# A change to a kernel

A Trainium2 kernel in raw Bass. Each change is traced through the code before it is run; then its result is given, and at the end why.

## The inputs

From the reference program:

~~~python
D_MODEL = 1024
BATCH = 1
SEQ = 512
DEPTH = 1
DA_HEADS = 8
DA_HEAD_DIM = 64
DA_V_DIM = 2 * DA_HEAD_DIM
DA_QK_W = DA_HEADS * 2 * DA_HEAD_DIM
DA_V_W = DA_HEADS * DA_V_DIM
Q_BLOCK = 128
DIL_PAIRS = ((128, 1), (512, 4), (2048, 16))
DIL_HEADS_PER_GROUP = 4
DIL_HEADS = DIL_HEADS_PER_GROUP * len(DIL_PAIRS)
DIL_HEAD_DIM = 64
DIL_W = DIL_HEADS * DIL_HEAD_DIM
DIL_OUT_W = DIL_HEADS_PER_GROUP * DIL_HEAD_DIM
N_BRANCH = 2
IN_COLS = 2 * DA_QK_W + DA_V_W + 3 * DIL_W + N_BRANCH * D_MODEL
ROPE_THETA = 500000.0
ROT_DIM = 16
D_FF = 2816
EPS = 1e-6
NEG = -1e30
DEPTH_2 = 2
N_EVEN = (DEPTH_2 + 1) // 2
N_ODD = DEPTH_2 // 2
ROPE_THETA_2 = 10000.0
BLOCK = 128
A_HEADS = 8
A_KV_HEADS = 2
A_GROUP = A_HEADS // A_KV_HEADS
A_HEAD_DIM = D_MODEL // 16
A_WINDOW = 128
A_WIDTH = A_HEADS * A_HEAD_DIM
A_KV_WIDTH = A_KV_HEADS * A_HEAD_DIM
B_WIDTH = D_MODEL // 2
POOL_WINDOWS = (2, 4, 8, 16)
B_GROUPS = len(POOL_WINDOWS)
B_GROUP_DIM = B_WIDTH // B_GROUPS
C_HEADS = 8
def setup_inputs(seed=0):
    out = dict(first_inputs(seed))
    for name, value in second_inputs(seed + 1).items():
        if name != "x":
            out[name + "_2"] = value
    return out
def setup_inputs(seed=0):
    import zlib
    import numpy as np
    out = dict(_drawn_inputs(seed))
    spreads = {}
    factors = {'g_post_ffn2': 3.168,
     'e_norm_mix_2': 6.667,
     'e_sink_2': 8.0,
     'e_pool_scale_2': 7.427,
     'o_norm_mix_2': 3.296,
     'o_g_cq_2': 21.602,
     'o_g_ckv_2': 59.238,
     'o_conv_b_2': 51.587,
     'o_lru_ba_2': 200.0,
     'o_lru_bx_2': 200.0,
     'norm_mlp_2': 9.907,
     'final_norm_2': 23.114}
    for name, (base, spread) in spreads.items():
        noise = np.random.default_rng([zlib.crc32(name.encode()), seed]).standard_normal(out[name].shape)
        drawn = base * np.exp(spread * noise) if base else spread * noise
        out[name] = __import__('jax').numpy.asarray(drawn.astype(out[name].dtype))
    for name, factor in factors.items():
        out[name] = (out[name] * factor).astype(out[name].dtype)
    return out
~~~

## The kernel

This version passes the check below. Parts that the changes do not touch are left out, as marked.

~~~python
import concourse.bass as bass
from concourse import mybir
from contextlib import ExitStack
import numpy as np
S = 512
D = 1024
FF1 = 2816
FF2 = 4096
EPS = 1e-6
NEG = -1e30
COLS = ["g_pre_ffn1:8", "g_post_ffn1:8", "g_pre_mix:8", "g_post_mix:8", "g_pre_ffn2:8", "g_post_ffn2:8",
        "g_subln:1", "e_norm:8", "pool_scale:4", "o_norm:8", "g_cq:2", "g_ckv:1", "conv_w:16", "conv_b:4",
# ... lines 13 to 20 left out
def groups(n, most=8):
    out, k = [], 0
    while k < n:
        m = min(most, n - k)
# ... lines 25 to 32 stand in the diff
    def add(key, mat, k0, kts, c0, w):
        plan.append((key, mat, k0, kts, c0, w))
    def col(tag, mat, n, kt=8, k_from=0):
        for k0, m in groups(kt):
# ... lines 37 to 58 left out
    for kind, n in DILATED_ORDER:
# ... lines 60 to 76 left out
    for kind, n in EVEN_ORDER:
# ... lines 78 to 121 left out
        self.i, self.free, self.was = i, (), ()
class Ring:
    def __init__(self, slots, free=()):
        self.slots = [s if isinstance(s, Slot) else Slot(s) for s in slots]
        self.i = 0
        for s in self.slots:
            s.free = free or s.free
    def full(self):
        return all(s.free is None for s in self.slots)
    def take(self):
        n = len(self.slots)
        for _ in range(n):
            s = self.slots[self.i % n]
            self.i += 1
            if s.free is not None:
                s.was, s.free = s.free, None
                return s
        raise AssertionError("every buffer is in use")
class Tile:
    def __init__(self, slot, x, m, k0):
        self.slot, self.bank, self.was, self.x, self.m, self.k0, self.end = slot, slot.i, slot.was, x, m, k0, None
    def freed(self, *events):
        self.slot.free = events
def work_order():
# ... lines 146 to 151 left out
    G, SB, TB, MB = Ring(bank[0:6]), Ring(bank[2:6]), Ring(bank[6:7]), Ring(bank[7:8])
    T, FT, SSR, SMR = Ring(range(4)), Ring(range(2)), Ring(range(1)), Ring(range(8))
# ... lines 154 to 164 left out
    NW = 4
# ... lines 166 to 179 left out
    def feat(keys, x, ring=None, m=128, k_from=0):
        t = Tile((ring or G).take(), x, m, k_from)
        k = k_from
        for ci, key in enumerate(keys):
            c = opened(key)
            kts = plan[c][3]
            last = ci == len(keys) - 1
            if kts > 4:
                put("mm", t, c, 0, 4, k, last)
                yield
                put("mm", t, c, 4, kts, k + 4, last)
            else:
                put("mm", t, c, 0, kts, k, last)
            k += kts
            closed.add(c)
            t.end = ("used", c)
            yield
        return t
    def run(gen):
        while True:
            try:
                next(gen)
            except StopIteration as s:
                return s.value
# ... lines 204 to 266 left out
        s.slot.free = (("sums", norm),)
# ... lines 268 to 274 left out
        b.free = (("var", norm),)
        b = MB.take()
        put("spread", norm, b.i, b.was, ("sm", q.i), spare.i if norm[0] == "y" else None)
        q.free, spare.free = (("spread", norm),), ()
# ... lines 279 to 283 left out
    def post_norm(s, norm, after, nxt, hfree, natural=False):
# ... lines 285 to 303 left out
        b.free = (("post", (s, 7)),)
# ... lines 305 to 327 left out
    def gate(s, f, tg, tu, afree):
        q, u = T.take(), T.take()
        put("gate", s, f, tg.bank, tu.bank, q.i, u.i, tg.end, tu.end, (*q.was, *u.was), afree)
        tg.freed(("g_scaled", (s, f)))
        tu.freed(("u_scaled", (s, f)))
        u.free = (("gated", (s, f)),)
        q.free = (("v_lo", (s, f)),)
    def ffn(s, tag, nxt, natural, afree, yfree, extra):
        end = None
        after = [None] * 8
        sy = None
        for half in range(2):
# ... lines 340 to 349 stand in the diff
                gate(s, half * 11 + f, tg, tu, afree)
                f += 1
                next(extra, None)
            hfree = (tu.end,)
            if half:
                sy = Sum(("y", s))
            for n in range(8):
                t = run(feat([(tag + f"d{half}", n, k0) for k0, _ in groups(11)], ("v", s, half * 11)))
# ... lines 358 to 368 left out
            afree = (end,)
# ... lines 370 to 402 left out
    filler = {"gen": None}
    def fill(n):
        for _ in range(n):
            if filler["gen"] is None:
                return
            try:
                next(filler["gen"])
            except StopIteration:
                filler["gen"] = None
# ... lines 412 to 417 left out
    def pipeline(units, n1, n2, ahead=False, tp=2, av=3):
        live = [None] * (av + 1)
        owed = 0.0
# ... lines 421 to 449 left out
    def rounds(units, order):
        live, owed = [None] * 4, 0.0
        for unit in units + [None] * max(n for n, _ in order):
# ... lines 453 to 466 left out
    def turn(stage, u, slot, nb, dst, after):
        for c in range(0, nb, 4):
            m = min(4, nb - c)
            tb = TB.take()
            put("turn", stage, u, c, m, slot.i, tb.i, dst.i, after, tb.was, dst.was)
            tb.free = (("turned", (stage, u, c)),)
            if c + m == nb:
                slot.free = (("turn", (stage, u, c)),)
            yield
# ... lines 476 to 485 left out
    sx = Sum(("h", 0))
    for j in range(8):
        sx.add(("x", 0, j), *x_at[j])
# ... lines 489 to 495 stand in the diff
        for t0 in range(0, 4, some):
            ts = [Tile(G.take(), ("h", 1), 128, 0) for _ in range(some)]
            for c in range(nch):
# ... lines 499 to 517 left out
    def rope(kind, key, t, after, pool=True):
# ... lines 519 to 521 left out
        r.free = s.free = ((name, key),)
# ... lines 523 to 550 left out
    def diff_unit(h, i):
        u = (h, i)
        qs, ks = ensure(("qa", h, 0)), ensure(("ka", h, 0))
        es, r = [EB.take(), EB.take()], SMR.take()
# ... lines 555 to 564 left out
        r.free = es[1].free = (("soft", ("diff", u)),)
        yield
        et = T.take()
# ... lines 568 to 572 left out
        et.free = (("out", ("diff", u)),)
# ... lines 574 to 584 left out
        tb.free = (("oa_lo", h),)
        o.free = (("sub_turn", h),)
# ... lines 587 to 590 left out
    va_free = (("out", ("diff", (7, 3))), ("sub_sq", (7, 3)))
    share_banks(6)
    EB, ED = Ring(range(2), va_free), Ring(range(1), va_free)
    token_major("vd", 0, 4, 512, 0, va_free)
    token_major("vd", 1, 2, 256, 512, va_free)
    def gated_a(n, where, free):
        t = yield from feat([("ga", n, 0)], ("h", 1))
        put("gate_a", n, t.bank, where, (t.end, *free))
        t.freed(("ga_scaled", n))
        t = yield from feat([("pa", n, 0)], ("oa",))
        put("gate_pa", n, t.bank, where, (t.end,))
        t.freed(("pa_gated", n))
        yield
    early = [("mg", 0), ("mg", 1), ("ya", 6), ("ya", 7)]
    def stream_dil():
        for kind, n in DILATED_ORDER:
            if kind == "d":
# ... lines 608 to 614 stand in the diff
    def dil_unit(p, i):
        u = (p, i)
        qs = [ensure(("qd", 2 * g + p, 0)) for g in range(3)]
        ks = [ensure(("kd", 2 * g + p, 0)) for g in range(3)]
        es, r, bs = EB.take(), SMR.take(), [SB.take() for _ in range(4)]
        put("dil_score", u, [q.i for q in qs], [k.i for k in ks], [b.i for b in bs], r.i, es.i,
            [q.tok for q in qs], [k.tok for k in ks], [b.was for b in bs], r.was, es.was)
        if i == 3:
            for s in qs + ks:
                s.free = (("score", ("dil", u, 3)),)
        for n, b in enumerate(bs):
            b.free = (("masked", ("dil", u, n % 2, n // 2)),)
        yield
        put("dil_exp", u, es.i, r.i)
        yield
        put("dil_soft", u, es.i, r.i)
        r.free = (("soft", ("dil", u)),)
        yield
        et = ED.take()
        yield from turn("dil", u, es, 12, et, (("soft", ("dil", u)),))
        if i == 0:
            outs[p] = MB.take()
        out = outs[p]
        put("dil_out", u, et.i, out.i, out.was)
        et.free = (("out", ("dil", u)),)
        if i == 3:
            put("parts", ("od", p), out.i, (("out", ("dil", u)),), ())
# ... lines 642 to 652 stand in the diff
    fill(10 ** 6)
    share_banks(6)
    SB.slots, TB.slots = bank[2:6], bank[6:7]
    a_end = (("out", ("dil", (1, 3))), ("p_lo", ("od", 1)), ("p_hi", ("od", 1)))
    for n in range(8):
        if n < EARLY:
            where, s1 = early[n], None
        else:
            s1 = T.take()
            where = ("tmps", s1.i)
            run(gated_a(n, where, s1.was))
        t = run(feat([("gb", n, 0)], ("h", 1)))
        s2 = T.take()
# ... lines 666 to 670 left out
        s2.free = (("merged", n),)
# ... lines 672 to 675 left out
    after = []
# ... lines 677 to 686 left out
    guard = (end, *x_at[7])
    ET2, EB2 = Ring(range(2), guard), Ring(range(3), guard)
    put("even_in", guard)
    def window_means():
        mean = []
        def halves():
            for g, q in mean:
                put("parts", ("dl", g), ("tmps", q.i), (("w_sub", g),), guard)
                q.free = (("p_lo", ("dl", g)),)
            mean.clear()
        for kind, g in EVEN_ORDER[2:]:
            t = Tile(G.take(), ("h", 3), 128, 0)
            c = opened((kind, g, 0))
            for kk in range(0, 8, 2):
                put("mm", t, c, kk, kk + 2, kk, True)
                if kk < 6:
                    yield
                if kk == 2:
                    halves()
            closed.add(c)
            t.end = ("used", c)
            if kind == "eq":
                done[("e", g)] = rope(("qe", g), ("e", g), t, guard)
                yield
                continue
            q = T.take()
            put("window", g, t.bank, q.i, t.end, q.was)
            t.freed(("w_scaled", g))
            mean.append((g, q))
            yield
        halves()
        c = opened(("pool", 0, 0))
        for g in range(4):
            t = Tile(G.take(), ("dl",), 128, g)
            t.end = ("used", c) if g == 3 else ("pooled", g)
            put("mm1", t, c, g, g, g == 3)
            put("pool_out", g, t.bank, guard)
            t.freed(("p_hi", ("cat", 3, 4 + g)), ("p_lo", ("cat", 3, 4 + g)))
            yield
        closed.add(c)
        for n in range(8):
            t = yield from feat([("eo", n, 1)], ("cat", 3), k_from=4)
            put("resid", ("even", 1), n, t.bank, (t.end, *x_at[n]))
            t.freed(("x_dve", (("even", 1), n)))
            x_at[n] = (("x_dve", (("even", 1), n)),)
    tk, tv, t0, t1 = side_by_side(("h", 3), ("ek", 0, 0), ("ev", 0, 0), ("eq", 0, 0), ("eq", 1, 0))
# ... lines 733 to 738 stand in the diff
    put("scale_tables", 3, (("load", "c2"), ("load", "s2")))
    done[("e", 4)] = rope(("qe", 4), ("e", 4), tk, guard, False)
    done[("e", 0)] = rope(("qe", 0), ("e", 0), t0, guard, False)
# ... lines 742 to 749 stand in the diff
    tb.free = (("ve", 3),)
    eouts = {}
    def even_unit(n, i):
        u = (n, i)
        m = min(i + 2, 4) - max(i - 1, 0)
        tq = ensure(("e", n))
        es, r, bs = EB2.take(), SMR.take(), [SB.take(), SB.take()]
        put("even_score", u, es.i, r.i, [b.i for b in bs], (tq, done[("e", 4)]), [b.was for b in bs], es.was, r.was)
        for c in range(2):
            bs[c].free = (("masked", ("even", u, c)),)
        yield
        put("even_exp", u, es.i, r.i)
        yield
# ... lines 763 to 772 stand in the diff
            eouts[n] = MB.take()
        out = eouts[n]
        put("even_out", u, et.i, out.i, out.was)
        et.free = (("out", ("even", u)),)
        if i == 3:
# ... lines 778 to 784 stand in the diff
    end_h = ("used", CH[("eq", 3, 0)])
    end = residual(4, ("cat", 3), lambda n: [("eo", n, 0)], (end_h,))
    def mlp(l, s, end, nxt):
        afree = (end, *x_at[7])
        def square(t, f):
            q = T.take()
            put("relu", s, f, t.bank, q.i, (t.end, *q.was), afree)
            t.freed(("relu", (s, f)))
            q.free = (("v_lo", (s, f)),)
        for half in range(2):
# ... lines 795 to 808 left out
            if half == 0:
# ... lines 810 to 814 left out
                afree = (t.end,)
# ... lines 816 to 818 left out
    guard = (end, *x_at[7])
# ... lines 820 to 844 left out
    b.free = (("lat_var", 1),)
    for sq, _ in lat:
        sq.free = (("lat_sums", 0),)
# ... lines 848 to 853 left out
    for n, (_, q) in enumerate(lat):
        put("lat_out", n, bs[n // 2].i, q.i)
        put("parts", ("cn", n), ("tmps", q.i), (("lat_out", n),), guard)
        q.free = (("p_lo", ("cn", n)),)
    for which, b in enumerate(bs):
        b.free = (("lat_out", 1 + which),)
# ... lines 860 to 931 left out
        xc.free = (("lru_ix", (tl, 1)),)
# ... lines 933 to 950 left out
        h0.free = h1.free = xg.free = (("gelu_out", tl),)
        yield
        put("parts", ("cat", 5, 4 + tl), ("lt", q.i), (("gelu_out", tl),), guard)
        q.free = (("p_lo", ("cat", 5, 4 + tl)),)
# ... lines 955 to 964 left out
        g.free = (("vo", tt),)
# ... lines 966 to 992 left out
        es = EB3.take()
        put("odd_exp", u, b.i, r.i, es.i, es.was)
        b.free = (("exp", ("odd", u)),)
# ... lines 996 to 998 left out
        et = T.take()
# ... lines 1000 to 1005 left out
        et.free = (("out", ("odd", u)),)
        r.free = (("o_in", u),)
# ... lines 1008 to 1015 left out
        o.free = (("odd_back", p),)
        tb.free = (("p_hi", ("cat", 5, p)), ("p_lo", ("cat", 5, p)))
# ... lines 1018 to 1059 left out
        for _ in old:
# ... lines 1061 to 1072 left out
    second = G.take()
# ... lines 1074 to 1081 left out
    def up(self, key):
        self.n += 1
        if Mark.counting:
            assert key not in self.at, key
            self.at[key] = self.n
        assert self.at[key] == self.n, key
        return self.sem, 1
# ... lines 1089 to 1095 left out
    def up(self):
        self.n += 1
        return self.sem, 1
# ... lines 1099 to 1103 left out
    def wait_ge(self, sem, n):
        if self.seen.get(id(sem), 0) < n:
            self.seen[id(sem)] = n
            self.engine.wait_ge(sem, n)
class Dry:
    def then_inc(self, sem, n):
        return self
    def wait_ge(self, sem, n):
        pass
# ... lines 1113 to 1116 left out
def program(nc, t):
    f32, f32r, i32 = mybir.dt.float32, mybir.dt.float32r, mybir.dt.int32
    A = mybir.AluOpType
    F = mybir.ActivationFunctionType
    AX = mybir.AxisListType
    MUL, ADD, SUB, MAX, MIN = A.mult, A.add, A.subtract, A.max, A.min
    places, ncols = col_places()
    plan, steps, open_sums = work_order()
    NR, NW, EW = 2, 4, 392
# ... lines 1126 to 1129 left out
    with ctx:
        def sb(name, shape, dt=f32, where=ctx):
            return where.enter_context(nc.sbuf_tensor(name, shape, dt))
# ... lines 1133 to 1145 left out
        tmps = sb("tmps", [128, 4, S])
        ftmps = sb("ftmps", [128, 2, S])
        ssb = sb("ssb", [128, 1, S])
# ... lines 1149 to 1160 left out
        banks = [bank[:, i, :] for i in range(8)]
        ahl = {}
        for s, tag, n in ((0, "f1a", 11), (1, "", 0), (2, "f2a", 11)):
            with ExitStack() as ph:
                if n:
                    ahl[s] = [sb(tag + "hi", [128, n, S], f32r, ph), sb(tag + "lo", [128, n, S], f32r, ph)]
        mix = ExitStack()
        oahi = sb("oahi", [128, 8, S], f32r, mix)
        oalo = sb("oalo", [128, 8, S], f32r, mix)
        odhi = sb("odhi", [128, 2, S], f32r, mix)
# ... lines 1171 to 1181 stand in the diff
        mix.close()
        with ExitStack() as ph:
            chi = sb("chi", [128, 8, S], f32r, ph)
            clo = sb("clo", [128, 8, S], f32r, ph)
            ve = sb("ve", [128, 4, 128], where=ph)
            et2 = sb("et2", [128, 2, 768], where=ph)
            mw = sb("mw", [128, 384], where=ph)
            eb2 = sb("eb2", [128, 3, 2 * EW], where=ph)
            icnt = sb("icnt", [128, 4, S], where=ph)
            up = [sb(f"up{i}", [128, 544], where=ph) for i in range(3)]
            dl = sb("dl", [128, 2, 4, S], f32r, ph)
# ... lines 1193 to 1195 left out
        with ExitStack() as ph:
# ... lines 1197 to 1202 left out
            eb3 = sb("eb3", [128, 3, S], where=ph)
# ... lines 1204 to 1213 left out
        dil_et = tmps[:, 0:3, :].rearrange("p a b -> p (a b)")
        def X(s):
            return xa if isinstance(s, int) and s < 3 else ya
        def buf(where):
            kind, i = where[0], where[-1]
            if kind == "x":
                return X(where[1])[:, i, :]
            if kind in ("y", "ya"):
                return ya[:, i, :]
            if kind == "lt":
                return lt[:, i, :] if i < 5 else fx[:, i - 5, :]
            if kind == "eb1536":
# ... lines 1226 to 1232 stand in the diff
        def DC(j, n=1):
            return dcols[:, j:j + n]
        def SM(i, a, n=1):
            return sm[:, 8 * i + a:8 * i + a + n]
# ... lines 1237 to 1271 left out
        score, masked, maxed, exp, soft = mark("score"), mark("masked"), mark("maxed"), mark("exp"), mark("soft")
        recip, soft_act = mark("recip"), mark("soft_act")
        turn, turned, out_mm = mark("turn"), mark("turned"), mark("out")
        sub_sq, sub_in, sub_root, sub_scaled = mark("sub_sq"), mark("sub_in"), mark("sub_root"), mark("sub_scaled")
        sub_turn, oa_hi, oa_lo = mark("sub_turn"), mark("oa_hi"), mark("oa_lo")
        ga_scaled, ga_sig, pa_gated = mark("ga_scaled"), mark("ga_sig"), mark("pa_gated")
        gb_scaled, gb_sig, pb_gated, merged = mark("gb_scaled"), mark("gb_sig"), mark("pb_gated"), mark("merged")
        mg_hi, mg_lo = mark("mg_hi"), mark("mg_lo")
# ... lines 1280 to 1329 left out
        for _, _, _, kts, _, w in plan:
# ... lines 1331 to 1360 left out
        def sync(sp):
            w = Waits(sp)
            def fetch(c):
                L, i, _ = chunk(c)
# ... lines 1365 to 1404 left out
        def tensor(pe):
# ... lines 1406 to 1409 left out
            def keep_busy(b, n):
                for _ in range(n if b is not None else 0):
                    pe.matmul(banks[b][:, 0:128], ones[:, :], ident[:, :], start=True, stop=True)
            for k, *a in steps:
                if k == "mm":
                    tile, c, k0, k1, k, last = a
                    kts, cw = plan[c][3], plan[c][5]
                    out = banks[tile.bank][0:tile.m, :]
                    _, _, i = chunk(c)
                    for kk in range(k0, k1):
# ... lines 1420 to 1423 left out
                        first = k == tile.k0
# ... lines 1425 to 1437 left out
                elif k == "mm1":
                    tile, c, kk, k, last = a
                    out = banks[tile.bank][:, :]
                    _, _, i = chunk(c)
# ... lines 1442 to 1452 left out
                elif k == "tm":
                    tiles, c, k, last, cw, t0 = a
                    _, _, i = chunk(c)
                    kts = plan[c][3]
                    for kk in range(kts):
                        for n, tile in enumerate(tiles):
# ... lines 1459 to 1471 left out
                            p = pe.matmul(out, xl, sh, start=False, stop=last and kk == kts - 1)
                            if kk == kts - 1 and tt == 3:
                                p.then_inc(*used.up(c))
                            elif last and kk == kts - 1 and n == len(tiles) - 1:
# ... lines 1476 to 1479 left out
                    w.wait_ge(*ones_set[0])
                    pe.matmul(banks[0][0:1, 0:1], ident[:, 0:1], ones[:, 0:1], start=True, stop=True)
                elif k == "sums":
                    norm, b, was, busy = a
# ... lines 1484 to 1489 stand in the diff
                        waits(tok)
                        for i in range(4):
                            p = pe.matmul(banks[b][:, i:i + 1], buf(where)[:, i * 128:i * 128 + 128], ones[:, 0:1],
                                          start=n == 0 and i == 0, stop=n == len(terms) - 1 and i == 3)
                    p.then_inc(*sums.up(norm))
                    keep_busy(busy, 7)
                elif k == "spread":
                    norm, b, was, col, busy = a
# ... lines 1498 to 1514 left out
                elif k == "lambda":
# ... lines 1516 to 1518 left out
                    pe.matmul(banks[b][:, 0:2], ones[:, :], SM(7, 0, 2), start=True, stop=True).then_inc(*lam_mm.up(0))
# ... lines 1520 to 1557 left out
                elif k == "turn":
                    stage, u, c, m, es, tb, et, after, was, ewas = a
# ... lines 1560 to 1648 left out
                elif k == "ev_turn":
                    v, tb, was, norm, half, guard = a
# ... lines 1651 to 1656 left out
                elif k == "uv":
                    tt, c, b, was, guard = a
                    _, _, i = chunk(c)
# ... lines 1660 to 1669 left out
        def scalar(act):
# ... lines 1671 to 1674 left out
            for k, *a in steps:
# ... lines 1676 to 1704 left out
                elif k == "gate":
                    s, f, gb, ub, q, u, ge, ue, was, afree = a
# ... lines 1707 to 1717 left out
                elif k == "relu":
                    s, f, b, q, after, afree = a
# ... lines 1720 to 1734 left out
                elif k == "tm_out":
                    tag, n, tt, b, end, cw, c0, norm, half, guard = a
                    if tt % 2:
# ... lines 1738 to 1740 left out
                        waits(guard)
                        act.activation(dst[:, tt, c0:c0 + cw], banks[b][:, 0:cw], F.Copy,
                                       scale=rcs[:, 4 * half + tt:4 * half + tt + 1]).then_inc(*tm_act.up((tag, n, tt)))
                elif k == "diff_score":
                    pass
                elif k == "diff_exp":
# ... lines 1747 to 1750 left out
                    for c in range(2):
                        waits(ewas[c])
                        act.activation(buf(("eb", es[c])), banks[bs[c]][:, :], F.Exp, bias=SM(r, 2 + c), scale=SC,
                                       accum_out=SM(r, 5) if c else HC(h, "sum", i, 1)).then_inc(
                                           *exp.up(("diff", (h, i), c)))
                elif k == "diff_out":
# ... lines 1757 to 1760 left out
                    act.activation(tmps[:, o, at0:at0 + 128], banks[b][:, at0:at0 + 128],
                                   F.Copy).then_inc(*sub_in.up((h, i)))
                    act.activation(mg[:, 0, 0:128], banks[b][:, at0:at0 + 128], F.Square,
                                   accum_out=HC(h, "sq", i, 1)).then_inc(*sub_sq.up((h, i)))
                elif k == "sub_scale":
                    h, o = a
                    w.wait_ge(*sub_root[h])
                    for i in range(4):
                        s = tmps[:, o, i * 128:i * 128 + 128]
                        w.wait_ge(*sub_in[h, i])
                        act.activation(s, s, F.Copy, scale=HC(h, "root", i, 1)).then_inc(*sub_scaled.up((h, i)))
                elif k == "sub_turn":
# ... lines 1773 to 1775 left out
                    act.activation(oahi[:, h, :], banks[tb][:, :], F.Copy, scale=DC(16)).then_inc(*oa_hi.up(h))
                elif k == "dil_score":
                    pass
                elif k == "dil_exp":
# ... lines 1780 to 1782 left out
                    for c in range(2):
                        s = es[:, 768 * c:768 * c + 768]
                        act.activation(s, s, F.Exp, bias=SM(r, 2 + c),
                                       accum_out=SM(r, 4 + c)).then_inc(*exp.up(("dil", u, c)))
                elif k == "even_score":
                    pass
                elif k == "even_exp":
                    (n, i), es, r = a
                    wd = (min(i + 2, 4) - max(i - 1, 0)) * 128 + 1
                    w.wait_ge(*maxed["even", (n, i)])
                    for c in range(2):
                        s = eb2[:, es, EW * c:EW * c + wd]
                        act.activation(s, s, F.Exp, bias=SM(r, 2 + c),
                                       accum_out=SM(r, 4 + c)).then_inc(*exp.up(("even", (n, i), c)))
                elif k == "even_soft":
# ... lines 1798 to 1807 stand in the diff
                    u, b, r, es, ewas = a
                    w.wait_ge(*maxed["odd", u])
                    waits(ewas)
                    act.activation(es_of("odd", es), banks[b][:, :], F.Exp, bias=SM(r, 1), scale=SC3,
                                   accum_out=SM(r, 2)).then_inc(*exp.up(("odd", u)))
                elif k == "turn":
                    stage, u, c, m, es, tb, et, after, was, ewas = a
                    w.wait_ge(*turn[stage, u, c])
                    waits(ewas)
                    act.activation(et_of(stage, et)[:, c * 128:(c + m) * 128], banks[tb][:, 0:m * 128],
                                   F.Copy).then_inc(*turned.up((stage, u, c)))
# ... lines 1819 to 1834 stand in the diff
                    act.activation(ya[:, n, :], banks[b][:, :], F.Copy).then_inc(*y_wo.up(n))
                elif k == "parts":
                    key, src, after, free = a
                    frm = buf(src) if isinstance(src, tuple) else banks[src][:, :]
                    waits(after)
                    waits(free)
                    act.activation(parts_of(key)[0], frm, F.Copy).then_inc(*p_hi.up(key))
                elif k == "pool_out":
                    g, b, guard = a
                    w.wait_ge(*at(("used", pool_chunk) if g == 3 else ("pooled", g)))
                    act.activation(chi[:, 4 + g, :], banks[b][:, :], F.Copy,
                                   scale=C("pool_scale", g)).then_inc(*p_hi.up(("cat", 3, 4 + g)))
                elif k == "ev_in":
                    b, v, after = a
                    waits(after)
                    act.activation(tmps[:, v, :], banks[b][:, :], F.Copy).then_inc(*ev_in.up(0))
                elif k == "ev_turn":
                    v, tb, was, norm, half, guard = a
                    w.wait_ge(*ev_turn[0])
                    w.wait_ge(*rstd[norm])
                    waits(guard)
                    for tt in range(4):
                        act.activation(ve[:, tt, :], banks[tb][:, tt * 128:tt * 128 + 128], F.Copy,
                                       scale=rcs[:, 4 * half + tt:4 * half + tt + 1]).then_inc(*ve_m.up(tt))
# ... lines 1859 to 1861 left out
                elif k == "kr_copies":
                    w.wait_ge(*roped_v["kr", 0])
                    for i in range(3):
                        act.activation(kh[64:96, i, :], kr[64:96, :], F.Copy).then_inc(*kr_copy.up(i))
                elif k == "uv":
                    tt, c, b, was, guard = a
                    w.wait_ge(*(used[c] if tt == 3 else uv_mm[tt]))
                    waits(guard)
                    act.activation(vo[:, tt, :], banks[b][:, :], F.Copy).then_inc(*vo_m.up(tt))
                elif k == "oq_copy":
                    h, b, q, after = a
                    waits(after)
                    act.activation(qh[0:64, q, :], banks[b][0:64, :], F.Copy).then_inc(*oq_copy.up(h))
                elif k == "ok_copy":
                    h, b, kq, after = a
                    waits(after)
                    act.activation(kh[0:64, kq, :], banks[b][0:64, :], F.Copy).then_inc(*ok_copy.up(h))
                elif k == "lat_in":
                    n, b, where, q, after = a
                    waits(after)
                    act.activation(buf(where), banks[b][:, :], F.Square).then_inc(*lat_sq.up(n))
                    act.activation(tmps[:, q, :], banks[b][:, :], F.Copy).then_inc(*lat_copy.up(n))
                elif k == "odd_out":
# ... lines 1885 to 1887 left out
                    w.wait_ge(*recip["odd", (h, i)])
                    waits(owas)
                    act.activation(tmps[:, o, at0:at0 + 64], banks[b][:, at0:at0 + 64], F.Copy,
                                   scale=SM(r, 5)).then_inc(*o_in.up((h, i)))
                elif k == "conv_in":
# ... lines 1893 to 1895 left out
                    act.activation(buf(("lt", xc)), xrp[:, 0:S], F.Identity, bias=C("conv_b", tl),
                                   scale=C("conv_w", tl)).then_inc(*conv_a.up(tl))
# ... lines 1898 to 1902 left out
                elif k == "lru_tanh":
                    tl, gs, ths, was = a
                    for dr in range(2):
# ... lines 1906 to 1908 left out
                        act.activation(buf(("lt", ths[dr])), buf(("lt", gs[2 * dr])), F.Tanh,
                                       scale=DC(40 + 4 * dr + tl)).then_inc(*lru_tanh.up((tl, dr)))
                elif k == "lru_exp":
                    tl, dr, r, q, was = a
                    w.wait_ge(*lru_tanh[tl, dr])
                    act.activation(buf(("lt", r)), buf(("lt", r)), F.Exp,
                                   scale=DC(32 + 4 * dr + tl)).then_inc(*lru_exp.up((tl, dr)))
# ... lines 1916 to 1928 left out
                elif k == "gelu_tanh":
                    tl, q = a
                    w.wait_ge(*gelu_arg[tl])
                    act.activation(buf(("lt", q)), buf(("lt", q)), F.Tanh,
                                   scale=float(np.sqrt(2 / np.pi) * 0.044715)).then_inc(*gelu_th.up(tl))
        def vector(dve):
# ... lines 1935 to 1957 left out
            for k, *a in steps:
# ... lines 1959 to 2035 left out
                elif k == "relu":
                    s, f, b, q, after, afree = a
# ... lines 2038 to 2087 left out
                elif k == "tm_out":
                    tag, n, tt, b, end, cw, c0, norm, half, guard = a
# ... lines 2090 to 2123 left out
                elif k == "diff_soft":
# ... lines 2125 to 2127 left out
                    dve.reciprocal(SM(r, 6), SM(r, 5)).then_inc(*chain.up())
# ... lines 2129 to 2133 left out
                    dve.scalar_tensor_tensor(e0, e1, SM(r, 7), e0, MUL, ADD).then_inc(*soft.up(("diff", u)))
                elif k == "dil_score":
# ... lines 2136 to 2141 left out
                    for c in range(2):
                        w.wait_ge(*score["dil", u, c])
                        dve.tensor_tensor_reduce(es[:, 768 * c:768 * c + 512], banks[bs[c]][:, :], m0[:, u[1], :], SC,
                                                 NEG, ADD, MAX, SM(r, 4 + c)).then_inc(*masked.up(("dil", u, c, 0)))
                    w.wait_ge(*score["dil", u, 3])
                    w.wait_ge(*masked["dil", u, 1, 0])
                    for c in range(2):
                        dve.tensor_tensor_reduce(es[:, 768 * c + 512:768 * c + 768], banks[bs[2 + c]][:, 0:256],
                                                 m12[:, :], SC, SM(r, 4 + c), ADD, MAX,
                                                 SM(r, c)).then_inc(*masked.up(("dil", u, c, 1)))
                    w.wait_ge(*masked["dil", u, 1, 1])
                    dve.tensor_scalar(SM(r, 2, 2), SM(r, 0, 2), -1.0, None, MUL).then_inc(*maxed.up(("dil", u)))
                elif k == "dil_soft":
# ... lines 2155 to 2157 left out
                    dve.reciprocal(SM(r, 6, 2), SM(r, 4, 2)).then_inc(*chain.up())
# ... lines 2159 to 2162 left out
                    p.then_inc(*soft.up(("dil", u)))
                elif k == "even_score":
                    (n, i), es, r, bs, toks, bwas, ewas, rwas = a
                    u, k0 = (n, i), max(i - 1, 0)
                    wd, mo = (min(i + 2, 4) - k0) * 128, (k0 - i + 1) * 128
# ... lines 2168 to 2170 left out
                    for c in range(2):
                        dve.tensor_copy(eb2[:, es, EW * c + wd:EW * c + wd + 1], C("sink", 4 * c + n))
                        w.wait_ge(*score["even", u, c])
                        dve.tensor_tensor_reduce(eb2[:, es, EW * c:EW * c + wd], banks[bs[c]][:, 0:wd], mw[:, mo:mo + wd],
                                                 SC, C("sink", 4 * c + n), ADD, MAX,
                                                 SM(r, c)).then_inc(*masked.up(("even", u, c)))
                    w.wait_ge(*masked["even", u, 1])
                    dve.tensor_scalar(SM(r, 2, 2), SM(r, 0, 2), -1.0, None, MUL).then_inc(*maxed.up(("even", u)))
                elif k == "even_recip":
# ... lines 2180 to 2185 stand in the diff
                    waits(rwas)
                    dve.tensor_reduce(SM(r, 0), banks[b][:, :], AX.X, MAX).then_inc(*chain.up())
                    w.wait_ge(*chain.now())
                    dve.tensor_scalar(SM(r, 1), SM(r, 0), -SC3, None, MUL).then_inc(*maxed.up(("odd", u)))
                elif k == "odd_recip":
                    u, r = a
                    w.wait_ge(*exp["odd", u])
                    dve.reciprocal(SM(r, 5), SM(r, 2)).then_inc(*recip.up(("odd", u)))
                elif k == "soft":
                    u, where, wd, r = a
                    es = buf(where)[:, 0:wd]
                    w.wait_ge(*exp[u])
                    dve.reciprocal(SM(r, 5), SM(r, 2)).then_inc(*chain.up())
                    w.wait_ge(*chain.now())
                    dve.tensor_scalar(es, es, SM(r, 5), None, MUL).then_inc(*soft.up(u))
                elif k == "sub_turn":
                    h, o, tb, was = a
                    w.wait_ge(*oa_hi[h])
                    dve.scalar_tensor_tensor(oalo[:, h, :], banks[tb][:, :], DC(16), oahi[:, h, :].bitcast(f32), MUL,
                                             SUB).then_inc(*oa_lo.up(h))
                elif k == "gate_a":
                    n, b, where, after = a
                    w.wait_ge(*rbm["h", 1])
                    waits(after)
                    dve.tensor_tensor(buf(where), banks[b][:, :], rb[:, :], MUL).then_inc(*ga_scaled.up(n))
                elif k == "gate_pa":
# ... lines 2212 to 2218 stand in the diff
                    waits(after)
                    dve.tensor_tensor(tmps[:, s2, :], banks[b][:, :], rb[:, :], MUL).then_inc(*gb_scaled.up(n))
                elif k == "merge":
# ... lines 2222 to 2230 stand in the diff
                    ph, pl = parts_of(key)
                    w.wait_ge(*p_hi[key])
                    waits(after)
                    waits(free)
                    dve.tensor_tensor(pl, frm, ph.bitcast(f32), SUB).then_inc(*p_lo.up(key))
# ... lines 2236 to 2252 left out
                elif k == "pool_out":
                    g, b, guard = a
                    key = ("cat", 3, 4 + g)
                    w.wait_ge(*p_hi[key])
                    dve.scalar_tensor_tensor(clo[:, 4 + g, :], banks[b][:, :], C("pool_scale", g),
                                             chi[:, 4 + g, :].bitcast(f32), MUL, SUB).then_inc(*p_lo.up(key))
                elif k == "softplus":
# ... lines 2260 to 2264 left out
                    dve.tensor_scalar(z2, z1, 2.0, None, ADD).then_inc(*chain.up())
# ... lines 2266 to 2272 left out
                    dve.tensor_scalar(z3, z2, 1.0 / 17, 1.0 / 15, MUL, ADD).then_inc(*chain.up())
                    for m in (13, 11, 9, 7, 5, 3, 1):
# ... lines 2275 to 2277 left out
                        dve.tensor_scalar(z3, z3, 1.0 / m, None, ADD).then_inc(*chain.up())
# ... lines 2279 to 2284 left out
                    dve.tensor_tensor(DC(40, 8), z0, z3, ADD).then_inc(*chain.up())
# ... lines 2286 to 2362 left out
        def gpsimd(pool):
# ... lines 2364 to 2367 left out
            for k, *a in steps:
# ... lines 2369 to 2371 left out
                elif k == "gate":
                    s, f, gb, ub, q, u, ge, ue, was, afree = a
# ... lines 2374 to 2378 left out
                elif k == "rope":
                    kind, key, b, ri, si, after, by_pool = a
                    if by_pool:
                        dst, rows, _, tab = rope_of(kind)
# ... lines 2383 to 2498 left out
    out["s2"] = np.tile(s[i] * sg, (2, 1)).astype(np.float32)
# ... lines 2500 to 2551 left out
    for _, mat, k0, kts, c0, n in plan:
# ... lines 2553 to 2597 left out
~~~

## The check

Each version is built for the chip and then run in the instruction-level simulator with its race detector on. The run must end, and the outputs must be finite and agree with the reference within bounds. A version can fail by a data race, a semaphore race, a deadlock, NaN or inf, wrong values, a read of memory that it has not written, or a refusal by the build. The simulator fills memory that was never written with NaN and refuses most reads of bytes that still belong to an earlier tile.

## Change 1, to the kernel above

~~~diff
--- before.py
+++ after.py
@@ -25,8 +25,8 @@
         out.append((k, m))
         k += m
     return out
-DILATED_ORDER = [("d", 1), ("a", 0), ("a", 1), ("d", 3), ("d", 5), ("a", 2), ("a", 3)]
-EARLY = 4
+DILATED_ORDER = [("d", 1), ("a", 0), ("a", 1), ("d", 3), ("d", 5), ("a", 2), ("a", 3), ("a", 4), ("a", 5)]
+EARLY = 6
 EVEN_ORDER = [("eq", 0), ("eq", 1), ("eu", 0), ("eu", 1), ("eq", 2), ("eu", 2), ("eu", 3), ("eq", 3)]
 def stream_plan():
     plan = []
@@ -340,10 +340,13 @@
             f = 0
             if half == 0:
                 g0, u0, g1, u1 = side_by_side(("h", s), *[(tag + c + "0", n, 0) for n in range(2) for c in "gu"])
+                g2 = run(feat([(tag + "g0", 2, 0)], ("h", s)))
                 R.step()
                 gate(s, 0, g0, u0, afree)
                 gate(s, 1, g1, u1, afree)
-                f = 2
+                gate(s, 2, g2, run(feat([(tag + "u0", 2, 0)], ("h", s))), afree)
+                next(extra, None)
+                f = 3
             while f < 11:
                 tg = run(feat([(tag + f"g{half}", half * 11 + f, 0)], ("h", s)))
                 tu = run(feat([(tag + f"u{half}", half * 11 + f, 0)], ("h", s)))
@@ -489,7 +492,7 @@
     R.begin(("h", 0))
     end = ffn(0, "f1", 1, False, (), (), rotary())
     guard = (end, *x_at[7])
-    QK = Ring(range(8), guard)
+    QK = Ring([(i + 2) % 8 for i in range(8)], guard)
     EB = Ring(range(6), guard)
     put("mix_masks", guard)
     def token_major(tag, n, nch, w, c0, gd, some=4):
@@ -608,7 +611,11 @@
                 yield from qk_tile(("qd", n, 0))
                 yield from qk_tile(("kd", n, 0))
             else:
-                yield from gated_a(n, early[n], va_free)
+                if n >= 4:
+                    q = QK.take()
+                    assert q.i >= 6
+                    early.append(("qk", q.i))
+                yield from gated_a(n, early[n], va_free if n < 4 else q.was)
     outs = {}
     share_banks(2)
     SB.slots, TB.slots = bank[2:6], bank[6:7]
@@ -642,11 +649,13 @@
             out.free = (("p_hi", ("od", p)), ("p_lo", ("od", p)))
     filler["gen"] = stream_dil()
     last, owed = None, 0.0
-    for unit in [dil_unit(p, i) for p in range(2) for i in range(4)] + [None]:
-        for l, fills in ((unit, 1.4), (last, 1.1), (last, 1.1), (last, 0), (unit, 1.1), (last, 0), (unit, 0)):
+    first, second = ([dil_unit(p, i) for i in range(4)] for p in range(2))
+    for unit in first + [None] + second + [None]:
+        pace = 1 if unit else 4
+        for l, fills in ((unit, 1.1), (last, 1), (last, 1), (last, 0), (unit, 1), (last, 0), (unit, 0)):
             if l:
                 next(l, None)
-            owed += fills
+            owed += fills * pace
             fill(int(owed))
             owed -= int(owed)
         last = unit
@@ -733,6 +742,8 @@
     v = T.take()
     put("ev_in", tv.bank, v.i, (tv.end, *v.was))
     tv.freed(("ev_in", 0))
+    filler["gen"] = window_means()
+    fill(3)
     R.step()
     while R.stage < 2:
         R.step()
@@ -742,8 +753,7 @@
     done[("e", 1)] = rope(("qe", 1), ("e", 1), t1, guard)
     share_banks(3)
     pair_banks(True)
-    filler["gen"] = window_means()
-    fill(5)
+    fill(2)
     tb = TB.take()
     put("ev_turn", v.i, tb.i, tb.was, R.norm, R.half, guard)
     v.free = (("ev_turn", 0),)
@@ -763,10 +773,10 @@
         put("even_recip", u, r.i)
         yield
         put("even_soft", u, es.i, r.i)
-        r.free = (("soft_act", ("even", u)),)
+        r.free = (("soft_act", ("even", u)), ("soft", ("even", u)))
         yield
         et = ET2.take()
-        for _ in turn("even", u, es, 2 * m, et, (("soft_act", ("even", u)),)):
+        for _ in turn("even", u, es, 2 * m, et, (("soft_act", ("even", u)), ("soft", ("even", u)))):
             pass
         yield
         if i == 0:
@@ -778,7 +788,7 @@
             put("parts", ("cat", 3, n), out.i, (("out", ("even", u)),), guard)
             out.free = (("p_hi", ("cat", 3, n)), ("p_lo", ("cat", 3, n)))
     rounds([even_unit(n, i) for n in range(4) for i in range(4)],
-           ((0, 0), (3, 0), (2, 1.3), (2, 0), (1, 1.3), (1, 0)))
+           ((1, 0), (0, 0), (3, 1.3), (2, 1.3), (1, 0), (1, 0)))
     fill(10 ** 6)
     share_banks(6)
     pair_banks(False)
@@ -1171,11 +1181,11 @@
         odlo = sb("odlo", [128, 2, S], f32r, mix)
         mg = sb("mg", [128, 2, S], where=mix)
         with ExitStack() as ph:
-            qk = sb("qk", [128, 8, S], where=ph)
             m0 = sb("m0", [128, 4, S], where=ph)
             eb = sb("eb", [128, 3072], where=ph)
             m12 = sb("m12", [128, 256], where=ph)
             hc = sb("hc", [128, 40], where=ph)
+            qk = sb("qk", [128, 8, S], where=ph)
         with ExitStack() as ph:
             mhi = sb("mhi", [128, 8, S], f32r, ph)
             mlo = sb("mlo", [128, 8, S], f32r, ph)
@@ -1226,7 +1236,7 @@
                 return eb[:, 1536 * i:1536 * i + 1536]
             if kind == "eb":
                 return eb[:, 512 * i:512 * i + 512]
-            return {"tmps": tmps, "ftmps": ftmps, "ssb": ssb, "mg": mg, "eb2": eb2, "eb3": eb3}[kind][:, i, :]
+            return {"tmps": tmps, "qk": qk, "ftmps": ftmps, "ssb": ssb, "mg": mg, "eb2": eb2, "eb3": eb3}[kind][:, i, :]
         def C(name, j=0, n=1):
             a = places[name][0] + j
             return cols[:, a:a + n]
@@ -1484,6 +1494,7 @@
                     terms = open_sums[norm].terms()
                     w.wait_ge(*ones_set[0])
                     waits(was)
+                    keep_busy(busy, 4)
                     for n, (where, tok) in enumerate(terms):
                         if n == len(terms) - 1:
                             keep_busy(busy, 3)
@@ -1798,10 +1809,8 @@
                     (n, i), es, r = a
                     wd = (min(i + 2, 4) - max(i - 1, 0)) * 128
                     w.wait_ge(*recip["even", (n, i)])
-                    for c in range(2):
-                        s = eb2[:, es, EW * c:EW * c + wd]
-                        p = act.activation(s, s, F.Copy, scale=SM(r, 6 + c))
-                    p.then_inc(*soft_act.up(("even", (n, i))))
+                    s = eb2[:, es, 0:wd]
+                    act.activation(s, s, F.Copy, scale=SM(r, 6)).then_inc(*soft_act.up(("even", (n, i))))
                 elif k == "odd_score":
                     pass
                 elif k == "odd_exp":
@@ -1819,16 +1828,16 @@
                 elif k == "gate_a":
                     n, b, where, after = a
                     w.wait_ge(*ga_scaled[n])
-                    act.activation(buf(where), buf(where), F.Sigmoid).then_inc(*ga_sig.up(n))
+                    act.activation(buf(where), buf(where), F.Tanh, scale=0.5).then_inc(*ga_sig.up(n))
                 elif k == "gate_b":
                     n, b, s2, after = a
                     w.wait_ge(*gb_scaled[n])
-                    act.activation(tmps[:, s2, :], tmps[:, s2, :], F.Sigmoid).then_inc(*gb_sig.up(n))
+                    act.activation(tmps[:, s2, :], tmps[:, s2, :], F.Tanh, scale=0.5).then_inc(*gb_sig.up(n))
                 elif k == "merge":
                     n, b, s2, where, after, a_end = a
                     w.wait_ge(*merged[n])
                     waits(a_end)
-                    act.activation(mhi[:, n, :], buf(where), F.Copy).then_inc(*mg_hi.up(n))
+                    act.activation(mhi[:, n, :], buf(where), F.Copy, scale=0.5).then_inc(*mg_hi.up(n))
                 elif k == "wo_out":
                     n, b, after = a
                     waits(after)
@@ -2180,6 +2189,12 @@
                     (n, i), r = a
                     w.wait_ge(*exp["even", (n, i), 1])
                     dve.reciprocal(SM(r, 6, 2), SM(r, 4, 2)).then_inc(*recip.up(("even", (n, i))))
+                elif k == "even_soft":
+                    (n, i), es, r = a
+                    wd = (min(i + 2, 4) - max(i - 1, 0)) * 128
+                    s = eb2[:, es, EW:EW + wd]
+                    w.wait_ge(*recip["even", (n, i)])
+                    dve.tensor_scalar(s, s, SM(r, 7), None, MUL).then_inc(*soft.up(("even", (n, i))))
                 elif k == "odd_score":
                     u, q, kq2, b, r, toks, rwas = a
                     w.wait_ge(*score["odd", u])
@@ -2212,7 +2227,8 @@
                     n, b, where, after = a
                     w.wait_ge(*ga_sig[n])
                     waits(after)
-                    dve.tensor_tensor(buf(where), buf(where), banks[b][:, :], MUL).then_inc(*pa_gated.up(n))
+                    dve.scalar_tensor_tensor(buf(where), buf(where), 1.0, banks[b][:, :], ADD,
+                                             MUL).then_inc(*pa_gated.up(n))
                 elif k == "gate_b":
                     n, b, s2, after = a
                     w.wait_ge(*rbm["h", 1])
@@ -2222,9 +2238,11 @@
                     n, b, s2, where, after, a_end = a
                     w.wait_ge(*gb_sig[n])
                     waits(after)
-                    dve.tensor_tensor(tmps[:, s2, :], tmps[:, s2, :], banks[b][:, :], MUL).then_inc(*pb_gated.up(n))
+                    dve.scalar_tensor_tensor(tmps[:, s2, :], tmps[:, s2, :], 1.0, banks[b][:, :], ADD,
+                                             MUL).then_inc(*pb_gated.up(n))
                     w.wait_ge(*mg_hi[n])
-                    dve.tensor_tensor(mlo[:, n, :], buf(where), mhi[:, n, :].bitcast(f32), SUB).then_inc(*mg_lo.up(n))
+                    dve.scalar_tensor_tensor(mlo[:, n, :], buf(where), 0.5, mhi[:, n, :].bitcast(f32), MUL,
+                                             SUB).then_inc(*mg_lo.up(n))
                 elif k == "parts":
                     key, src, after, free = a
                     frm = buf(src) if isinstance(src, tuple) else banks[src][:, :]
~~~

### Trace

1. Hunks in order.
- `DILATED_ORDER` gains ("a",4), ("a",5); `EARLY` is 6.
- `ffn` half 0 issues `g2` before `R.step()`, then gates f=0,1,2 and starts the loop at f=3.
- `QK` ring order is rotated by 2.
- `stream_dil` puts gates 4 and 5 in `qk` slots.
- The dilated loop gets a drain round and new pacing.
- `window_means` starts three steps earlier.
- Even softmax scaling is split: ACT scales half 0, DVE half 1. `r.free` and the turn wait on `soft_act` and `soft`.
- `rounds` order changes.
- `qk` is allocated last in its phase, and `buf` learns "qk".
- `sums` gains `keep_busy(busy, 4)`.
- Sigmoid becomes Tanh at scale 0.5, with matching `scalar_tensor_tensor` forms and 0.5 in the merge.

2. Early gates: does `assert q.i >= 6` hold? Slot order is 2,3,4,5,6,7,0,1. With two takes for each of eight diff heads (16) and six "d" pairs (12), the next takes are numbers 28 and 29, positions 4 and 5, slots 6 and 7. The diff-stream takes are in left-out lines, so this count is inferred from the `ensure` keys.

3. A busy slot would be skipped and spoil that count. Takes 16 to 21 (d0, d2, d4) stay held until `dil_unit(0,3)` puts its score. Three rounds of 1.1+1+1+1 = 4.1 give 12 fills before that. The stream reaches d3 after d1 (at least 4 yields), a0 (2+2+1 = 5) and a1 (5): at least 14. So d3 takes slots 2 and 3 after they are freed, and a4 comes much later. Slots 6 and 7 then carry `q.was = ("score", ("dil", (0,3), 3))`, and `gate_a` waits on `(t.end, *free)`. The DVE write into the slot follows PE's last read.

4. Drain round: with `unit` None, pace 4, `last` = (0,3) gets its remaining steps and 16 fills run. `outs[0]` in `MB` is freed by the `parts` put before `outs[1] = MB.take()`. `EB` and `ED` only see lower pressure. `ensure` still forces d1, d3, d5 before (1,0).

5. Are qk slots 6 and 7 overwritten while the merge still needs them? `m0` is 8192 bytes per partition, `eb` 12288, `m12` 1024, `hc` 160: 21664 before `qk`. Slot 6 starts at 21664 + 6·2048 = 33952. The next phase's `mhi` and `mlo` take 2·16384 = 32768 from the same base. No overlap, with 1184 bytes to spare. That explains the moved allocation; with `qk` first, slot 6 at 12288 would lie under `mhi`. The phase total is unchanged.

6. `mhi`/`mlo` now cover m0, eb, m12, hc, qk slots 0 to 4 and part of slot 5. The first `mhi` write does `waits(a_end)`, which includes `out` of dil (1,3); that follows its turn, softmax and scores, the last readers there. `mlo` follows `mg_hi`. After `mix` closes, `dl` spans about 66624 to 83008 from the mix base, and slot 6 lies at 45056 + 33952 = 79008, so they overlap. `parts` for ("dl", g) waits `guard = (end, *x_at[7])`, and `end` follows the merged product that reads `mg_lo`. The exact definition of `end` is left out, but `x_at[7]` is also behind the merged products.

7. Names: `early` begins with four entries; a4 and a5 append indices 4 and 5 before `fill(10 ** 6)` returns, so `early[n]` exists for n<6. For n of 6, 7 the temporary path is kept. The s2 takes of n = 0..3 still precede the first s1. Whether the rest of `stream_plan` skips by `EARLY` is left out.

8. Algebra: sigmoid(x) = (1 + tanh(x/2))/2. `(buf + 1.0) * bank` is 2·sig·pa, and gate_b likewise; the sum is twice the merged value. `mhi` takes scale 0.5, `mlo` is buf·0.5 − mhi. Consistent. Each DVE instruction has at most one PSUM tensor input, as the Trainium skill's PSUM page requires. Waits `ga_sig`, `gb_sig`, `pa_gated` and `mg_hi` are kept.

9. `ffn`: four tiles plus `g2` hold five of six G banks; gates 0 and 1 release four before `u2` is taken. `next(extra, None)` runs once, as the f=2 trip did. Chunk order g2, u2 follows the pairs. The matmuls of g2 need only the unscaled `h` parts, so no wait on the norm is reversed. The bank use inside `R.step` is only partly printed; `MB` is bank 7, outside G.

10. `window_means` earlier: `fill(3)` runs eu 0 with kk = 0, 2, 4, each yielding; no `window` put yet. After the norm loop, `fill(2)` issues kk=6 and `window`, then the first piece of eu 1. The total of five is unchanged. The tile's bank may belong to SB after `share_banks(3)`, but Slot objects are shared, `free` is None until `t.freed(("w_scaled", g))`, and `take` skips it. `share_banks` itself is left out. PE accumulation into that bank is not disturbed by groups in other banks.

11. Even softmax: DVE does `w.wait_ge(*recip["even", (n, i)])`, an explicit semaphore for the same-engine read of `SM(r, 7)`, so the DVE read-after-write warning is met. recip waited on `exp` c=1, whose increments follow c=0. ACT writes [0, wd), DVE writes [EW, EW+wd), wd ≤ 384 < 392: disjoint. The turn waits for both, and `r` is freed on both. The printed uses of `soft` increment it from DVE, in step order, so its count has one producer.

12. `rounds`: order (1),(0),(3),(2),(1),(1). Steps per unit: score at age 0; exp, recip, soft at age 1; turn at age 2; out at age 3. That is six, matching the generator. `EB2`: ages 0, 1 and 2 hold three of three, age 2 freed by its turn later in the round. `ET2`: out precedes the next turn, one held. The slot reused by unit k was freed by the turn of k−3, put in round k−1, so no engine waits for work queued behind itself.

13. `keep_busy(busy, 4)` comes after `waits(was)`, before the terms. The earlier call already wrote that bank after the same wait; does an earlier term's `tok` perhaps cover the spare bank? For a single-term sum the old call had only `was`, but the construction of `was` is left out, so this stays open in part. The operands `ones` and `ident` are constants, and `ones_set` is waited on.

14. Weighing: no printed line shows a fault. The riskiest new access is the gate values in qk slots 6 and 7 across the phase change; the moved allocation (33952 ≥ 32768) and `q.was` close it. Remaining risk is the unseen spare-bank wait in `sums` and `share_banks` with a tile in flight. The forecast is a pass.

Verdict before the run: it passes the check (chance of passing: 82 in 100).

### Result

The version passed the check. It also gave the right result on a Trainium2 chip.

## Why change 1 passed

A near version read memory that it had not written, or went out of bounds:

~~~text
RuntimeError: Attempt to read data for sbuf tensor qk (id: 43) accessed memory that's potentially conflicting with
  - mhi (line 1141, 
~~~

From that version to this one:

~~~diff
--- before.py
+++ after.py
@@ -493,5 +493,5 @@
     end = ffn(0, "f1", 1, False, (), (), rotary())
     guard = (end, *x_at[7])
-    QK = Ring(range(8), guard)
+    QK = Ring([(i + 2) % 8 for i in range(8)], guard)
     EB = Ring(range(6), guard)
     put("mix_masks", guard)
@@ -614,4 +614,5 @@
                 if n >= 4:
                     q = QK.take()
+                    assert q.i >= 6
                     early.append(("qk", q.i))
                 yield from gated_a(n, early[n], va_free if n < 4 else q.was)
@@ -1181,9 +1182,9 @@
         mg = sb("mg", [128, 2, S], where=mix)
         with ExitStack() as ph:
-            qk = sb("qk", [128, 8, S], where=ph)
             m0 = sb("m0", [128, 4, S], where=ph)
             eb = sb("eb", [128, 3072], where=ph)
             m12 = sb("m12", [128, 256], where=ph)
             hc = sb("hc", [128, 40], where=ph)
+            qk = sb("qk", [128, 8, S], where=ph)
         with ExitStack() as ph:
             mhi = sb("mhi", [128, 8, S], f32r, ph)
~~~

The riskiest place is the two new gate values. They stay in `qk` slots across a phase change, while `mhi` and `mlo` (16384 bytes each per partition) are laid over the old phase from the same base.

In the near version `qk` came first and the ring was `Ring(range(8), guard)`. Takes 28 and 29 land on positions 4 and 5, hence slots 4 and 5, bytes 8192 to 12288, wholly inside `mhi`. The message names `qk` and `mhi`. The reader is likely the merge, which takes `buf(where)` for n = 4 or 5; the message does not print the instruction.

Now `m0`, `eb`, `m12` and `hc` fill 8192 + 12288 + 1024 + 160 = 21664 bytes before `qk`, and `[(i + 2) % 8 for i in range(8)]` sends those takes to slots 6 and 7. They start at 33952, 1184 bytes past the 32768 bytes of the two new tensors. With the move alone, slots 4 and 5 would span 29856 to 33952, reaching into `mlo` (not run). `assert q.i >= 6` pins the choice.

The deciding rule comes from the checker's terms and the message: the simulator refuses most reads, under the old name, of bytes that a later tensor has taken over. Sharing an address range is not itself the fault, since `qk` slots 0 to 4 and part of slot 5 lie under `mhi` and `mlo` in the passing version too. The layout arithmetic comes from the code.

The trace in hindsight. The forecast was right. Step 5 decided it: slot 6 at 33952 against 32768; its remark that `qk` first would put the slot under `mhi` points towards the near version's fault, which lay in slots 4 and 5. Steps 2 and 3 gave the slot numbers; with the ring order they recount correctly. 

Step 2 rested on left-out takes; the passing `assert q.i >= 6` settles that both slots are at least 6. Steps 6, 7, 9, 10 and 13 leaned on unseen lines (`end`, `stream_plan`, `R.step`, `share_banks`, `was`). The pass settles for the simulator that the added `keep_busy` and the early tile of `window_means` raise no reported conflict.

To carry over. When a value is kept in a buffer past the phase that allocated it, compute the byte range of the exact ring slot it gets and compare it with every tensor the next phases write before its last read.
